# Summation of the adaLN modulation rows in the mLSTM phase moved from VectorE to ScalarE and GpSimd

A Trainium2 kernel in raw Bass, reviewed for correctness before it was run.

## The reference

~~~python
import jax, jax.numpy as jnp
from jax import lax
import numpy as np
D_MODEL = 1024
BATCH = 1
SEQ = 2048
DEPTH = 1
DEC_BATCH = 1
DEC_SEQ = 32
PAST_LEN = 1024
CHUNK = 64
D_MIX = D_MODEL
ML_HEADS = 4
ML_DIM = 128
ML_WIDTH = ML_HEADS * ML_DIM
SB_HEADS = 8
SB_DIM = 64
SB_WIDTH = SB_HEADS * SB_DIM
Q_BLOCK = 128
D_FF = 2816
CONV_W = 3
EPS = 1e-6
SPLIT_SIZES = (ML_WIDTH, ML_WIDTH, ML_WIDTH, ML_WIDTH, ML_HEADS, ML_HEADS, SB_WIDTH, SB_WIDTH, SB_WIDTH)
D_IN = 4 * ML_WIDTH + 2 * ML_HEADS + 3 * SB_WIDTH
kernel_name = "hymba_mlstm_stickbreaking_convffn_step"
def rmsnorm(x, w):
    xf = x.astype(jnp.float32)
    y = xf * lax.rsqrt(jnp.mean(xf * xf, axis=-1, keepdims=True) + EPS)
    return (y * w.astype(jnp.float32)).astype(x.dtype)
def adaln(c, w_ada, b_ada):
    mod = jax.nn.silu(c) @ w_ada + b_ada
    return jnp.split(mod[:, None, :], 6, axis=-1)
def split_proj(proj):
    idx, acc = [], 0
    for s in SPLIT_SIZES[:-1]:
        acc += s
        idx.append(acc)
    return jnp.split(proj, idx, axis=-1)
def mlstm_chunk(state, inp):
    C, n, m = state
    q, k, v, ig, lf = inp
    L = q.shape[2]
    b = jnp.cumsum(lf, axis=-1)
    causal = jnp.tril(jnp.ones((L, L), dtype=bool))
    d_log = jnp.where(causal, b[..., :, None] - b[..., None, :] + ig[..., None, :], -jnp.inf)
    inter = b + m[..., None]
    m_t = jnp.maximum(inter, jnp.max(d_log, axis=-1))
    w_intra = jnp.exp(d_log - m_t[..., None])
    w_inter = jnp.exp(inter - m_t)
    s = jnp.einsum('bhtd,bhsd->bhts', q, k) * w_intra
    num = w_inter[..., None] * jnp.einsum('bhtd,bhde->bhte', q, C) + jnp.einsum('bhts,bhse->bhte', s, v)
    den = w_inter * jnp.einsum('bhtd,bhd->bht', q, n) + jnp.sum(s, axis=-1)
    h = num / jnp.maximum(jnp.abs(den), jnp.exp(-m_t))[..., None]
    b_last = b[..., -1]
    w_k = b_last[..., None] - b + ig
    m_new = jnp.maximum(b_last + m, jnp.max(w_k, axis=-1))
    decay = jnp.exp(b_last + m - m_new)
    wk = jnp.exp(w_k - m_new[..., None])
    C_new = decay[..., None, None] * C + jnp.einsum('bhs,bhsd,bhse->bhde', wk, k, v)
    n_new = decay[..., None] * n + jnp.einsum('bhs,bhsd->bhd', wk, k)
    return (C_new, n_new, m_new), h
def mlstm_prompt(q, k, v, ig, lf):
    B, H, T, _ = q.shape
    nc = T // CHUNK
    def to_chunks(t):
        return jnp.moveaxis(t.reshape(t.shape[:2] + (nc, CHUNK) + t.shape[3:]), 2, 0)
    init = (jnp.zeros((B, H, ML_DIM, ML_DIM), jnp.float32),
            jnp.zeros((B, H, ML_DIM), jnp.float32),
            jnp.zeros((B, H), jnp.float32))
    state, h = lax.scan(mlstm_chunk, init, (to_chunks(q), to_chunks(k), to_chunks(v), to_chunks(ig), to_chunks(lf)))
    h = jnp.moveaxis(h, 0, 2).reshape(B, H, T, ML_DIM)
    return h, state
def stick_breaking_block(q, k, v, q_pos, k_pos):
    z = jnp.einsum('bhtd,bhsd->bhts', q, k).astype(jnp.float32) * (SB_DIM ** -0.5)
    mask = k_pos[None, :] < q_pos[:, None]
    log_beta = jnp.where(mask, jax.nn.log_sigmoid(z), -jnp.inf)
    log_1m = jnp.where(mask, jax.nn.log_sigmoid(-z), 0.0)
    rest = lax.cumsum(log_1m, axis=3, reverse=True) - log_1m
    a = jnp.exp(log_beta + rest)
    return jnp.einsum('bhts,bhsd->bhtd', a.astype(v.dtype), v)
def sb_prompt(q, k, v):
    B, H, T, d = q.shape
    nb = T // Q_BLOCK
    qb = jnp.moveaxis(q.reshape(B, H, nb, Q_BLOCK, d), 2, 0)
    k_pos = jnp.arange(T)
    def one_block(args):
        q_blk, start = args
        return stick_breaking_block(q_blk, k, v, start + jnp.arange(Q_BLOCK), k_pos)
    o = lax.map(one_block, (qb, jnp.arange(nb) * Q_BLOCK))
    return jnp.moveaxis(o, 0, 2).reshape(B, H, T, d)
def conv_ffn(h, conv_state, w_up, w_conv, b_conv, w_down):
    u = h @ w_up
    T = u.shape[1]
    padded = jnp.concatenate([conv_state.astype(u.dtype), u], axis=1)
    uc = sum(padded[:, j:j + T] * w_conv[j] for j in range(CONV_W)) + b_conv
    a, g = jnp.split(uc, 2, axis=-1)
    out = (jax.nn.silu(a) * g) @ w_down
    return out, padded[:, -(CONV_W - 1):]
def trunk_layer(x, c, p, ml_state=None, k_past=None, v_past=None, conv_state=None):
    B, T, _ = x.shape
    sh1, sc1, g1, sh2, sc2, g2 = adaln(c, p['w_ada'], p['b_ada'])
    h = rmsnorm(x, p['norm1_w']) * (1 + sc1) + sh1
    mq, mk, mv, mo, mi, mf, sq, sk, sv = split_proj(h @ p['w_in'])
    def heads(t, nh):
        return t.reshape(B, T, nh, -1).transpose(0, 2, 1, 3).astype(jnp.float32)
    q_a = heads(mq, ML_HEADS)
    k_a = heads(mk, ML_HEADS) * (ML_DIM ** -0.5)
    v_a = heads(mv, ML_HEADS)
    ig = (mi + p['b_ig']).astype(jnp.float32).transpose(0, 2, 1)
    lf = jax.nn.log_sigmoid((mf + p['b_fg']).astype(jnp.float32)).transpose(0, 2, 1)
    if ml_state is None:
        h_cell, ml_new = mlstm_prompt(q_a, k_a, v_a, ig, lf)
    else:
        st = tuple(s.astype(jnp.float32) for s in ml_state)
        ml_new, h_cell = mlstm_chunk(st, (q_a, k_a, v_a, ig, lf))
    h_cell = rmsnorm(h_cell.transpose(0, 2, 1, 3), p['ml_norm_w']).reshape(B, T, ML_WIDTH).astype(x.dtype)
    y_a = h_cell * jax.nn.sigmoid(mo)
    q_b = rmsnorm(sq.reshape(B, T, SB_HEADS, SB_DIM), p['sb_q_norm_w'])
    k_rows = rmsnorm(sk.reshape(B, T, SB_HEADS, SB_DIM), p['sb_k_norm_w'])
    v_rows = sv.reshape(B, T, SB_HEADS, SB_DIM)
    if k_past is None:
        o_b = sb_prompt(q_b.transpose(0, 2, 1, 3), k_rows.transpose(0, 2, 1, 3), v_rows.transpose(0, 2, 1, 3))
    else:
        P = k_past.shape[1]
        k_all = jnp.concatenate([k_past.astype(k_rows.dtype), k_rows], axis=1).transpose(0, 2, 1, 3)
        v_all = jnp.concatenate([v_past.astype(v_rows.dtype), v_rows], axis=1).transpose(0, 2, 1, 3)
        o_b = stick_breaking_block(q_b.transpose(0, 2, 1, 3), k_all, v_all, P + jnp.arange(T), jnp.arange(P + T))
    y_b = rmsnorm(o_b.transpose(0, 2, 1, 3).reshape(B, T, SB_WIDTH), p['sb_out_norm_w'])
    mix = jnp.concatenate([y_a, y_b], axis=-1) @ p['w_out']
    x = x + g1 * mix
    h2 = rmsnorm(x, p['norm2_w']) * (1 + sc2) + sh2
    if conv_state is None:
        conv_state = jnp.zeros((B, CONV_W - 1, 2 * D_FF), x.dtype)
    f_out, conv_new = conv_ffn(h2, conv_state, p['w_up'], p['w_conv'], p['b_conv'], p['w_down'])
    x = x + g2 * f_out
    return x, ml_new, k_rows, v_rows, conv_new
def setup_inputs(seed: int = 0) -> dict:
    key = jax.random.key(seed)
    ks = jax.random.split(key, 32)
    nrm = lambda k, shape: jax.random.normal(k, shape, jnp.float32)
    return {
        "x_prompt": nrm(ks[0], (BATCH, SEQ, D_MODEL)),
        "x_sample": nrm(ks[1], (DEC_BATCH, DEC_SEQ, D_MODEL)),
        "c_prompt": nrm(ks[2], (BATCH, D_MODEL)),
        "c_sample": nrm(ks[3], (DEC_BATCH, D_MODEL)),
        "state_mlstm_c": 0.1 * nrm(ks[4], (DEPTH, DEC_BATCH, ML_HEADS, ML_DIM, ML_DIM)),
        "state_mlstm_n": 0.5 * nrm(ks[5], (DEPTH, DEC_BATCH, ML_HEADS, ML_DIM)),
        "state_mlstm_m": 0.5 * nrm(ks[6], (DEPTH, DEC_BATCH, ML_HEADS)),
        "cache_sb_k": nrm(ks[7], (DEPTH, DEC_BATCH, PAST_LEN, SB_HEADS, SB_DIM)),
        "cache_sb_v": nrm(ks[8], (DEPTH, DEC_BATCH, PAST_LEN, SB_HEADS, SB_DIM)),
        "state_ffn_conv": nrm(ks[9], (DEPTH, DEC_BATCH, CONV_W - 1, 2 * D_FF)),
        "w_ada": 0.5 * D_MODEL ** -0.5 * nrm(ks[10], (DEPTH, D_MODEL, 6 * D_MODEL)),
        "b_ada": 0.01 * nrm(ks[11], (DEPTH, 6 * D_MODEL)),
        "norm1_w": 1.0 + 0.02 * nrm(ks[12], (DEPTH, D_MODEL)),
        "w_in": D_MODEL ** -0.5 * nrm(ks[13], (DEPTH, D_MODEL, D_IN)),
        "b_ig": 0.1 * nrm(ks[14], (DEPTH, ML_HEADS)),
        "b_fg": 3.0 + 0.5 * nrm(ks[15], (DEPTH, ML_HEADS)),
        "ml_norm_w": 1.0 + 0.02 * nrm(ks[16], (DEPTH, ML_HEADS, ML_DIM)),
        "sb_q_norm_w": 1.0 + 0.02 * nrm(ks[17], (DEPTH, SB_DIM)),
        "sb_k_norm_w": 1.0 + 0.02 * nrm(ks[18], (DEPTH, SB_DIM)),
        "sb_out_norm_w": 1.0 + 0.02 * nrm(ks[19], (DEPTH, SB_WIDTH)),
        "w_out": D_MIX ** -0.5 * nrm(ks[20], (DEPTH, D_MIX, D_MODEL)),
        "norm2_w": 1.0 + 0.02 * nrm(ks[21], (DEPTH, D_MODEL)),
        "w_up": D_MODEL ** -0.5 * nrm(ks[22], (DEPTH, D_MODEL, 2 * D_FF)),
        "w_conv": CONV_W ** -0.5 * nrm(ks[23], (DEPTH, CONV_W, 2 * D_FF)),
        "b_conv": 0.01 * nrm(ks[24], (DEPTH, 2 * D_FF)),
        "w_down": D_FF ** -0.5 * nrm(ks[25], (DEPTH, D_FF, D_MODEL)),
    }
def reference(x_prompt, x_sample, c_prompt, c_sample, state_mlstm_c, state_mlstm_n, state_mlstm_m,
              cache_sb_k, cache_sb_v, state_ffn_conv, w_ada, b_ada, norm1_w, w_in, b_ig, b_fg,
              ml_norm_w, sb_q_norm_w, sb_k_norm_w, sb_out_norm_w, w_out, norm2_w, w_up, w_conv,
              b_conv, w_down):
    weights = {"w_ada": w_ada, "b_ada": b_ada, "norm1_w": norm1_w, "w_in": w_in, "b_ig": b_ig,
               "b_fg": b_fg, "ml_norm_w": ml_norm_w, "sb_q_norm_w": sb_q_norm_w,
               "sb_k_norm_w": sb_k_norm_w, "sb_out_norm_w": sb_out_norm_w, "w_out": w_out,
               "norm2_w": norm2_w, "w_up": w_up, "w_conv": w_conv, "b_conv": b_conv, "w_down": w_down}
    y_p, y_s = x_prompt, x_sample
    pc, pn, pm, pk, pv, pf = [], [], [], [], [], []
    sc, sn, sm, sk, sv, sf = [], [], [], [], [], []
    for l in range(DEPTH):
        p = {name: w[l] for name, w in weights.items()}
        y_p, (c_new, n_new, m_new), k_new, v_new, f_new = trunk_layer(y_p, c_prompt, p)
        pc.append(c_new); pn.append(n_new); pm.append(m_new); pk.append(k_new); pv.append(v_new); pf.append(f_new)
        y_s, (c_new, n_new, m_new), k_new, v_new, f_new = trunk_layer(
            y_s, c_sample, p, (state_mlstm_c[l], state_mlstm_n[l], state_mlstm_m[l]),
            cache_sb_k[l], cache_sb_v[l], state_ffn_conv[l])
        sc.append(c_new); sn.append(n_new); sm.append(m_new); sk.append(k_new); sv.append(v_new); sf.append(f_new)
    return (y_p, y_s,
            jnp.stack(pc), jnp.stack(pn), jnp.stack(pm), jnp.stack(pk), jnp.stack(pv), jnp.stack(pf),
            jnp.stack(sc), jnp.stack(sn), jnp.stack(sm), jnp.stack(sk), jnp.stack(sv), jnp.stack(sf))
_drawn_inputs = setup_inputs
def setup_inputs(seed=0):
    import zlib
    import numpy as np
    out = dict(_drawn_inputs(seed))
    spreads = {}
    factors = {'cache_sb_k': 4.362,
     'b_fg': 2.693,
     'ml_norm_w': 8.0,
     'sb_q_norm_w': 8.0,
     'sb_k_norm_w': 2.823,
     'sb_out_norm_w': 8.0,
     'norm2_w': 2.784,
     'b_conv': 8.0}
    for name, (base, spread) in spreads.items():
        noise = np.random.default_rng([zlib.crc32(name.encode()), seed]).standard_normal(out[name].shape)
        drawn = base * np.exp(spread * noise) if base else spread * noise
        out[name] = __import__('jax').numpy.asarray(drawn.astype(out[name].dtype))
    for name, factor in factors.items():
        out[name] = (out[name] * factor).astype(out[name].dtype)
    return out
~~~

## The kernel before

This version passed the check below.

Parts that the change does not touch are left out, as marked.

~~~python
from contextlib import ExitStack
import numpy as np
import concourse.bass as bass
from concourse import mybir
F32 = mybir.dt.float32
F32R = mybir.dt.float32r
ACT = mybir.ActivationFunctionType
ALU = mybir.AluOpType
AX = mybir.AxisListType
P = 128
D = 1024
KD = D // P
SEQ, DEC, PAST = 2048, 32, 1024
NPT = SEQ // P
NT = NPT + 1
TOK = NT * P
MH, MD = 4, 128
SH, SD = 8, 64
W5 = 512
FF = 2816
NF = FF // P
EPS = 1e-6
FAR = -1e30
NPB = PAST // P
NMOD = 2 * KD
# ... lines 26 to 37 left out
class Kernel:
# ... lines 39 to 41 left out
    def sem(self, name):
        self.nsem += 1
        self.own.append(self.nc.alloc_semaphore(f"{name}_{self.nsem}"))
# ... lines 45 to 54 left out
    def scratch(self, name, shape, dt=F32):
        self.d[name] = self.nc.dram_tensor(name, shape, dt, kind="Internal").ap()
        return self.d[name]
def sbuf(nc, ctx, name, shape, dt=F32):
    return ctx.enter_context(nc.sbuf_tensor(name, shape, dt))
def psum(nc, ctx, name, shape):
    return ctx.enter_context(nc.psum_tensor(name, shape, F32))
# ... lines 62 to 81 left out
def front(k, c, gc, dec, firstK, firstQ):
    nc, d = k.nc, k.d
    NG, NN = 7, 2
    ORDER = (0, 1, 2, 3, 5, 6, 4)
    G0 = ORDER.index(5)
    FIRST = G0 * NT
    NQ = NG * KD
    NR, NW, NS, NB, NX = 2, 12, 3, 4, 3
    AHEAD = NW - KD
    BY_ACT = 4
    HN = MH * NT
    last = NT - 1
    END = (NG * NT - 1) % NS
# ... lines 95 to 123 left out
    with ExitStack() as s:
# ... lines 125 to 151 left out
        R = psum(nc, s, "pR", [P, 4, W5])
# ... lines 153 to 167 left out
        GH, UH, UL, GL = rounded(0), rounded(1), rounded(2), rounded(5)
# ... lines 169 to 200 left out
        def _(sp):
# ... lines 202 to 259 left out
            for n in range(NS):
                sp.wait_ge(stored[n], 16 * (len(range(n, NG * NT, NS)) - int(n == END)))
            sp.wait_ge(first_head_in, 16 * 6)
        @block.scalar
        def _(act):
# ... lines 265 to 293 left out
            def take(n):
# ... lines 295 to 301 left out
                if t < last:
                    nc.scalar.activation(stage[:, n % NS], acc[:, n % NB],
                                         ACT.Sigmoid if ORDER[g] == 4 else ACT.Copy).then_inc(taken, 1)
                    return
                copy(stage[:, n % NS], acc[:, n % NB]).then_inc(sample_copied, 1)
# ... lines 307 to 544 left out
        def _(pool):
            g_ = nc.gpsimd
            def split_low(q):
                pool.wait_ge(w_high, q + 1)
                g_.tensor_tensor(shaped(q, weight(q, 1)), raw_at(q), shaped(q, weight(q, 0)).bitcast(F32),
                                 ALU.subtract).then_inc(w_low, 1)
            def low(t):
                pool.wait_ge(h_high, t + 1)
                to = hL[:, :, tok(t)] if t < NPT else hH[:, :, SEQ + DEC:SEQ + 2 * DEC]
# ... lines 554 to 731 left out
def attention(k, c, firstK, firstQ, nx, front_stored):
    nc, d = k.nc, k.d
    W4, NPB1 = 4, NPB + 1
    PROMPT, SAMPLE, KEYS, QUERIES = range(4)
# ... lines 736 to 744 left out
    N = len(items)
    scored = [n for n in range(N) if items[n][0] in (PROMPT, SAMPLE)]
    rank = {n: m for m, n in enumerate(scored)}
    M = len(scored)
# ... lines 749 to 769 left out
    NZ, NX, RB, RS, RA, RC, RO = 3, 2, 4, 8, 8, 4, 4
# ... lines 771 to 781 left out
    with ExitStack() as s:
        Q = sbuf(nc, s, "aq", [P, 2, 2, SEQ], F32R)
        K = sbuf(nc, s, "ak", [P, 2, SEQ], F32R)
        V = sbuf(nc, s, "av", [P, 2, NPT, SD])
        B = sbuf(nc, s, "aB", [P, RB, W5])
        S = sbuf(nc, s, "aS", [P, RS, W5])
        C = sbuf(nc, s, "aC", [P, RC, SEQ + 1])
        A = sbuf(nc, s, "aA", [P, RA, W5])
# ... lines 790 to 797 left out
        OT = sbuf(nc, s, "aOT", [P, 2, 2 * P])
        halves = sbuf(nc, s, "ahalves", [P, SD])
        blank = sbuf(nc, s, "bblank", [P, W5])
        Z = psum(nc, s, "a_z", [P, NZ, W5])
        X = psum(nc, s, "a_x", [P, NX, W5])
        O = psum(nc, s, "a_out", [P, 2, W5])
# ... lines 804 to 843 left out
        def _(sp):
# ... lines 845 to 912 left out
            for n in range(RO):
                sp.wait_ge(stored[n], 16 * SH * NPT // RO - 32 * int(n == RO - 1))
            sp.wait_ge(sample_stored, 16 * 9)
            sp.wait_ge(next_in, 16 * 10)
# ... lines 917 to 934 left out
        def _(act):
# ... lines 936 to 946 left out
            def copy_out(n, m):
# ... lines 948 to 957 left out
                if 0 in rows:
                    e = rows.index(0)
                    one, other = slice(e * P, (e + 1) * P), slice((1 - e) * P, (2 - e) * P)
                    nc.scalar.activation(to[0:SD, one], at[0:SD, one], ACT.Copy).then_inc(out_copied, 1)
                    nc.scalar.activation(to[:, other], at[:, other], ACT.Copy).then_inc(out_copied, 1)
                else:
                    nc.scalar.activation(to, at, ACT.Copy).then_inc(out_copied, 2)
            for n in steps:
                scores(passing, n + 2)
# ... lines 967 to 1006 left out
        def _(pool):
            nc.gpsimd.memset(C[:, :, SEQ:], 1.0).then_inc(edge_set, 1)
            nc.gpsimd.memset(qs[:], 0.0).then_inc(sample_set, 1)
            nc.gpsimd.memset(blank[:], 0.0).then_inc(sample_set, 1)
            nc.gpsimd.tensor_copy(far_s[:], c["far_r"][:, 0:DEC].bitcast(F32).unsqueeze(1).to_broadcast([P, 4, DEC])
                                  ).then_inc(sample_set, 1)
            def set_next(i):
                own, sel = nx["mheads"], nc.gpsimd.affine_select
                if i == 0:
                    nc.gpsimd.memset(own[:], 0.0).then_inc(next_set, 1)
                elif i in (1, 2):
                    pool.wait_ge(next_set, i)
                    sel(out=own[:], in_=own[:], compare_op=ALU.not_equal, fill=1.0, base=-MH * (i - 1),
                        pattern=[[-1, MH], [0, P]], channel_multiplier=1).then_inc(next_set, 1)
                elif i == 3:
                    pool.wait_ge(next_set, 3)
                    nc.gpsimd.tensor_copy(nx["mRU"][:], own[:].unsqueeze(1).to_broadcast([2 * MH + 2, 2, MH, P])).then_inc(next_set, 1)
                elif i == 4:
                    nc.gpsimd.tensor_scalar(nx["mLG"][:], blank[0:2 * MH + 2, 0:2 * P].rearrange("p (u t) -> p u t", t=P), 1.0, None,
                                            ALU.add).then_inc(next_set, 1)
                elif i == 5:
                    nc.gpsimd.memset(nx["mVI"][:], 1.0).then_inc(next_set, 1)
            for m, n in enumerate(scored):
                buf, a, b = left(n)
                pool.wait_ge(left_ready, m + 1)
                pool.wait_ge(stop_ready, m + 1)
                at = part(S, RS, n)
                nc.gpsimd.tensor_tensor(at, at, buf[:, a + 1:b + 1], ALU.mult).then_inc(w_ready, 1)
                if items[n][0] == PROMPT and items[n][1] == SH - 3 and top(n):
                    set_next(items[n][2])
        @block.tensor
        def _(pe):
# ... lines 1039 to 1079 left out
            def av(n, m):
# ... lines 1081 to 1090 left out
                at = side(n) * P
                for j, b in enumerate(blocks(n)):
                    if kind == PROMPT:
                        e = b % 2
# ... lines 1095 to 1105 left out
            def turn_out(n, m):
                kind, h, i, g = items[n]
                if not ends(n) or kind != PROMPT:
                    return
                p = prompt_duo(n)
                pe.wait_ge(out_copied, 2 * p + 2)
                if p == 0:
                    pe.wait_ge(nought_set, 2)
                for e, row_ in enumerate(duos[h][names[both(n)][2]]):
                    used = slice(0, SD if row_ == 0 else P)
                    mm = nc.tensor.matmul(O[:, both(n) % 2, 2 * P + e * SD:2 * P + (e + 1) * SD], OT[used, p % 2, e * P:(e + 1) * P],
# ... lines 1117 to 1125 left out
def mlstm_output_ffn(k, c, gc, dec, nx, o_rows_stored):
    nc, d = k.nc, k.d
    MA = MD + 1
    qkv_in = [k.sem("qkv_loaded0"), k.sem("qkv_loaded1")]
    ug_in = [k.sem("ug_loaded0"), k.sem("ug_loaded1")]
    stored = [k.sem("h_stored0"), k.sem("h_stored1")]
    (ones_ready, state_in, k_scaled, q_weighted, v_ready, vw_ready, turned, q_taken, k_taken, qw_taken, d_ready, s_ready,
     dm_ready, w_ready, sw_ready, num_ready, u_ready, decayed, c_ready, dn_ready, ab_ready, fl_ready, rd_ready, h_ready,
     c_stored) = k.sems(
        "ones_ready", "state_loaded", "k_scaled", "q_weighted", "v_ready", "v_weighted", "qk_turned", "q_taken", "k_taken",
        "qw_taken", "exponent_ready", "scores_ready", "exponent_masked", "weights_ready", "scores_weighted",
        "numerator_ready", "update_ready", "memory_decayed", "memory_ready", "den_ready", "den_abs", "den_floored",
        "den_inverse", "h_ready", "memory_stored")
    w_in = [k.sem("w_ada_loaded0"), k.sem("w_ada_loaded1")]
    wo_in = [k.sem("w_out_loaded0"), k.sem("w_out_loaded1")]
    wo_high, wo_low = k.sems("w_out_high", "w_out_low")
    bias_in, mod_psum, mod_ready, mod_turned, mod_row, mod_stored, plus_one, scale_ready = k.sems(
        "bias_loaded", "mod_summed", "mod_ready", "mod_turned", "mod_row_ready", "mod_stored", "scale_plus_one", "scale_ready")
    parts_joined, down_joined = k.sems("sample_parts_joined", "down_parts_joined")
    NM = 6 * KD - NMOD
    thirds = ((0, 86), (86, 172), (172, 2 * P))
    y_in = [k.sem(f"tile_loaded{n}") for n in range(4)]
    res_in = [k.sem("residual_loaded0"), k.sem("residual_loaded1")]
    x1_stored = [k.sem("x1_stored0"), k.sem("x1_stored1")]
    h2_stored = [k.sem("h2_stored0"), k.sem("h2_stored1")]
    (squared, root_ready, inverse_ready, x1_scaled, x1_turned, h2_act, h2_dve) = k.sems(
        "x1_squared", "x1_root", "x1_inverse", "x1_scaled", "x1_turned", "h2_act_part", "h2_dve_part")
    BY_ACT = 4
    (gate_in, rows_in, summed, std_ready, rstd_ready, normed, weighted, y_ready, y_turned,
# ... lines 1155 to 1157 left out
    NV = 5
    WT = (SEQ + DEC) // NV
    KH = KD // 2
    WIDE, NARROW = 3 * WT, 2 * WT
    LATE = SEQ - WIDE
    NU = 2 + WIDE
    NR = 6
    ND = 2 * NT
    SWITCH = NT
    WIDE_STORES = 32
    NARROW_STORES = 48
# ... lines 1169 to 1196 left out
    SLOT = 2 * KH * WT * 4
    TILE = 2 * NF * P
    HEAD, SLOTS, SUMS, U_AT, STD, LEFT, TAIL = 2272, 28896, 122080, 142560, 156416, 183040, 207616
    with ExitStack() as s:
# ... lines 1201 to 1216 left out
        V = placed(nc, "fV", HEAD, [P, 2, WIDE])
# ... lines 1218 to 1223 left out
        U = placed(nc, "fU", U_AT, [P, 2, NU])
        E = placed(nc, "fE", U_AT + 10016, [P, WT])
# ... lines 1226 to 1230 left out
        row_places = [(1, STD + TILE * 4), (3, HEAD + 2 * WIDE * 4), *((3, SLOTS + n * SLOT) for n in range(1, 7))]
        rows = [placed(nc, f"drows{m}", at, [P, n, 2, W5], F32R) for m, (n, at) in enumerate(row_places)]
        rows_plain = [placed(nc, f"drows_plain{m}", at, [P, n, 2, W5]) for m, (n, at) in enumerate(row_places)]
        ring = placed(nc, "dring", SLOTS, [P, NR, W5])
        res2 = placed(nc, "dx", HEAD, [P, 2, W5])
# ... lines 1236 to 1264 left out
        wa = sbuf(nc, s, "mwa", [P, 2, KD, 2 * P])
        mod_rows = sbuf(nc, s, "mmod_rows", [2, NM * P])
        x, LG, RU, VI = (nx[name] for name in ("mx", "mLG", "mRU", "mVI"))
        sbuf(nc, s, "mx_room", [P, 2, 3, MH, MD])
        sbuf(nc, s, "mLG_room", [2, 2, MH, P])
        sbuf(nc, s, "mRU_room", [2 * MH + 2, 2, MH, P])
        ks = sbuf(nc, s, "mks", [P, 2, MH, MD])
        qw = sbuf(nc, s, "mqw", [P, 2, MH, MD])
        sbuf(nc, s, "mVI_room", [P, 2, MH, MA])
        VU = sbuf(nc, s, "mVU", [P, 2, MH, MA])
        T = sbuf(nc, s, "mT", [P, 2, 3, MH, P])
        DM = sbuf(nc, s, "mDM", [P, MH, P])
        WX = sbuf(nc, s, "mWX", [P, MH, P])
        SW = sbuf(nc, s, "mSW", [P, 2, MH, P])
        C = [sbuf(nc, s, "mC0", [P, MH, MA]), sbuf(nc, s, "mC1", [P, MH, MA])]
        dn = sbuf(nc, s, "mdn", [P, 4, MH])
        H = sbuf(nc, s, "mH", [P, 2, MH, MD])
        block = s.enter_context(nc.Block())
        pairs = lambda ap: ap[:, :, 0:2 * MA].rearrange("p b (h e) -> p b h e", e=MA)
        heads = lambda ap: ap.rearrange("p (b h) e -> p b h e", b=2)
        per_head = lambda col, n: col.unsqueeze(2).to_broadcast([P, MH, n])
        def chunks(eng, before, slot, after):
            before((0, 0, 0))
            for t in range(2):
                slot((t, t, 0), (t + 1, 1 - t, t))
            with eng.Fori(1, NPT // 2 - 1) as i:
                slot((2 * i, 0, i), (2 * i + 1, 1, i))
                slot((2 * i + 1, 1, i), (2 * i + 2, 0, i + 1))
            for t in range(NPT - 2, NPT):
                slot((t, t % 2, t // 2), (t + 1, (t + 1) % 2, (t + 1) // 2))
            after((NPT, 0, NPT // 2))
        sample = lambda i: int(isinstance(i.t, int) and i.t == NPT)
        first = lambda i: isinstance(i.t, int) and i.t == 0
        final = Turn(NPT, NPT % 4, NPT // 4)
        def modulated(i, kk):
            return c["A2"][:, kk, sample(i):sample(i) + 1], c["mod"][:, 3 * KD + kk, sample(i):sample(i) + 1]
# ... lines 1301 to 1308 left out
        f1, f2, g1, g2 = (raw[:, j, a * KH:(a + 1) * KH] for j in range(2) for a in range(2))
        fixed = lambda g: isinstance(g, int)
        F, G = range(2)
        def place_of(kk):
# ... lines 1313 to 1328 left out
        def _(sp):
# ... lines 1330 to 1356 left out
            def load_up(i, j):
                sp.dma_start(raw[:, j], d["w_up"].rearrange("(q p) n -> p q n", p=P)
                             [:, :, bass.ds(j * FF + i * P, P)]).then_inc(raw_in[j], 16)
            def next_up(g, i):
                sp.wait_ge(w_low[F], g + 1)
# ... lines 1362 to 1365 left out
            def load_second(g, i):
                sp.wait_ge(w_low[G], g + 1)
                sp.dma_start(raw[:, G, KH:KD], d["w_up"].rearrange("(q p) n -> p q n", p=P)
                             [:, KH:KD, bass.ds(FF + i * P, P)]).then_inc(raw_in[G], 16)
            def store_sums(i):
                own = bass.ds(i, 1)
# ... lines 1372 to 1388 left out
            def store_narrow(i):
                sp.wait_ge(act_ready, NF + i + 1)
                own = bass.ds(i, 1)
                full, rest = divmod(WIDE, P)
                at = P - rest
# ... lines 1394 to 1420 left out
            def weights(t, u, r):
                at_least(sp, mod_psum, t - 1)
                sp.dma_start(wa[:, u], d["w_ada"].rearrange("(k p) n -> p k n", p=P)
                             [:, :, bass.ds(t * 2 * P + NMOD * P, 2 * P)]).then_inc(w_in[u], 16)
                sp.dma_start(wL_plain[:, bass.ds(t, 1)].rearrange("p o n -> p (o n)"),
                             d["w_out"].rearrange("(k p) n -> k p n", p=P)[bass.ds(r, 1), :, u * W5:(u + 1) * W5]
                             .rearrange("o p n -> (o p) n")).then_inc(wo_in[u], 16)
            weights(0, 0, 0)
            sp.dma_start(mod_rows[:], d["b_ada"][:, NMOD * P:].to_broadcast([2, NM * P])).then_inc(bias_in, 16)
            sp.dma_start(C[1][:], d["c_init"]).then_inc(state_in, 16)
            for t in range(2, 4):
                body(t, t % 2, t // 2)
            with sp.Fori(2, NPT // 2) as i:
                body(2 * i, 0, i)
                body(2 * i + 1, 1, i)
            body(NPT, 0, NPT // 2)
            sp.dma_start(wrow[:], d["y_norms"]).then_inc(rows_in, 16)
            sp.wait_ge(*o_rows_stored)
            for t in range(3):
                sp.wait_ge(stored[t % 2], 16 * (t // 2) + 16)
                load(Turn(t, t, 0))
            sp.wait_ge(mod_row, NPT)
            sp.dma_start(d["mods"], mod_rows[:]).then_inc(mod_stored, 16)
            sp.wait_ge(vw_ready, NT)
            sp.wait_ge(d_ready, NT)
            sp.wait_ge(turned, NT)
            residual(Turn(0, 0, 0))
            sp.wait_ge(mod_stored, 16)
            sp.wait_ge(mod_turned, 1)
            for n in range(2):
                src = d["mods"][n:n + 1, (2 * KD - NMOD) * P:(3 * KD - NMOD) * P]
                sp.dma_start(gate[:, n], src.to_broadcast([P, D])).then_inc(gate_in, 16)
            sp.wait_ge(c_ready, NT)
            for t in range(2):
# ... lines 1455 to 1543 left out
            load_x(ND - 1)
            sp.wait_ge(ends_stored, 32)
        @block.gpsimd
        def _(pool):
            def first_low_half(j):
                pool.wait_ge(w_high[j], 1)
                nc.gpsimd.tensor_tensor(upL[:, j], raw[:, j], upH[:, j].bitcast(F32), ALU.subtract).then_inc(w_low[j], 1)
            def store_y(n):
                w, b = act_of(n)[1], n % 2
                pool.wait_ge(out_ready, n + 1)
                pool.dma_start(d["y_out"][tok(n % NT), cols(n)], y2[:, b]).then_inc(y_stored[b], 16)
            nc.gpsimd.memset(C[0][:], 0.0).then_inc(ones_ready, 1)
            def body(t, u, r, first):
                pool.wait_ge(h_ready, t + 1)
                pool.dma_start(d["h_d"][tok(t), :], H[:, u].rearrange("p h e -> p (h e)")).then_inc(stored[u], 16)
                if not (isinstance(t, int) and t == NPT):
                    pool.wait_ge(wo_high, t + 1)
                    at = bass.ds(t, 1)
                    nc.gpsimd.tensor_tensor(halves(wL)[:, at], wL_plain[:, at], halves(wH)[:, at].bitcast(F32),
                                            ALU.subtract).then_inc(wo_low, 1)
            tiles(pool, body)
            def store(i):
                pool.wait_ge(x1_ready, i.t + 1)
                pool.dma_start(d["x1_d"][tok(i.t), :], mix[:, i.u]).then_inc(x1_stored[i.u], 16)
                if not first(i):
                    store_h2(i.ahead(-1))
                if isinstance(i.t, int) and i.t == NPT - 4:
                    first_low_half(F)
                    first_low_half(G)
            def store_h2(i):
                pool.wait_ge(h2_act, i.t + 1)
                pool.wait_ge(h2_dve, i.t + 1)
                pool.dma_start(d["h2_d"][:, :, tok(i.t)], h2[:, i.u]).then_inc(h2_stored[i.u], 16)
            turns_of_four(pool, store)
# ... lines 1578 to 1580 left out
            for kk in range(0, NF, 2):
                pool.wait_ge(second_high, kk + 1)
                top, low = row(kk)
                nc.gpsimd.tensor_tensor(low, ring[:, kk % NR], top.bitcast(F32), ALU.subtract).then_inc(second_low[0], 1)
            for n in range(SWITCH - 1, ND):
                store_y(n)
# ... lines 1587 to 1589 left out
        def _(act):
            def spread(i):
                act.wait_ge(y_in[i.j], 48 * i.q + 48)
                at_least(act, rstd_ready, i.t - 3)
                for h in range(MH + 1):
                    span = slice(h * MD, (h + 1) * MD) if h < MH else slice(W5, D)
                    op = nc.scalar.activation(sq[:, span], y[:, i.j, span], ACT.Square, accum_out=st[:, i.j, 0, h:h + 1])
                op.then_inc(summed, 1)
                act.wait_ge(summed, i.t + 1)
# ... lines 1599 to 1601 left out
            def high(i):
                act.wait_ge(y_turned, i.t + 1)
                at_least(act, mix_ready, i.t - 1)
                nc.scalar.activation(yH[:, i.u], yT[:].rearrange("p (j e) -> p j e", e=P), ACT.Copy).then_inc(y_high, 1)
            def squares(i):
                act.wait_ge(x1_ready, i.t + 1)
# ... lines 1608 to 1612 left out
            def scale_rows(i):
                act.wait_ge(inverse_ready, i.t + 1)
                at_least(act, x1_turned, i.t - 1)
                nc.scalar.activation(xn[:, i.u], mix[:, i.u], ACT.Copy, scale=xst[:, i.u, 2:3]).then_inc(x1_scaled, 1)
            def shift(i):
                act.wait_ge(x1_turned, i.t + 1)
# ... lines 1619 to 1623 left out
            def tile_slot(i):
# ... lines 1625 to 1635 left out
                if isinstance(i.t, int) and i.t == NPT - 3:
                    act.wait_ge(h_in, 16)
                    nc.scalar.activation(stdH, std_plain[:], ACT.Copy).then_inc(h_high, 1)
            copy = lambda to, at: nc.scalar.activation(to, at, ACT.Copy)
            def high_half(j, g, narrow=False):
# ... lines 1641 to 1680 left out
            def take_c21(g, at):
                act.wait_ge(done["P4"], g + 1)
                if not (fixed(g) and g == 0):
                    act.wait_ge(conv_done, 2 * g)
                copy(U[:, G, at:at + WT], bank_b).then_inc(g_taken, 1)
            def take_sf(g):
                act.wait_ge(done["SF"], g + 1)
                if not (fixed(g) and g == 0):
                    act.wait_ge(conv_done, 2 * g - 1)
                copy(U[:, F, 2:2 + WT], bank_sf).then_inc(f_taken, 1)
            def take_sg(g):
                act.wait_ge(done["SG"], g + 1)
                if not (fixed(g) and g == 0):
                    act.wait_ge(conv_done, 2 * g)
                copy(U[:, G, 2:2 + WT], bank_sg).then_inc(g_taken, 1)
# ... lines 1696 to 1718 left out
                take_c11(g, 2)
                high_half(F, g + 1, True)
                take_c21(g, 2)
                high_half(G, g + 1, True)
            def first_high(kk):
                act.wait_ge(*first_row_in(kk))
                copy(row(kk)[0], row_plain(kk)).then_inc(row_high, 1)
            def act_high(n):
                at, w, t = act_of(n)
                act.wait_ge(act_in[n % 3], 16 * (n // 3) + 16)
                copy(at[:, 0, :, 0:w], acts_plain[n % 3][:, 1, :, 0:w]).then_inc(a_high, 1)
            act.preload_act_table_set("natural_log_exp_and_others")
            def split_w(t, u, r):
                act.wait_ge(wo_in[u], 16 * r + 16)
                at = bass.ds(t, 1)
                nc.scalar.activation(halves(wH)[:, at], wL_plain[:, at], ACT.Copy).then_inc(wo_high, 1)
            def body(t, u, r, first):
                at_least(act, qkv_in[u], 48 * r)
                if not first:
                    act.wait_ge(turned, t - 1)
                    act.wait_ge(u_ready, t - 1)
                nc.scalar.activation(ks[:, u], x[:, u, 1], ACT.Copy, scale=MD ** -0.5).then_inc(k_scaled, 1)
                nc.scalar.activation(VI[:, u, :, 0:MD], x[:, u, 2], ACT.Copy).then_inc(v_ready, 1)
                if not (isinstance(t, int) and t == 0):
                    split_w(t - 1, 1 - u, r - 1 + u)
                act.wait_ge(turned, t + 1)
                nc.scalar.activation(T[:, u, 1], pT[:, 1].rearrange("p (h e) -> p h e", e=P), ACT.Copy).then_inc(qw_taken, 1)
                nc.scalar.activation(T[:, u, 0], pT[:, 0].rearrange("p (h e) -> p h e", e=P), ACT.Copy).then_inc(q_taken, 1)
                act.wait_ge(dm_ready, t + 1)
                at_least(act, sw_ready, t)
                nc.scalar.activation(WX[:], DM[:], ACT.Exp).then_inc(w_ready, 1)
            tiles(act, body)
            for t in range(3):
                spread(Turn(t, t, 0))
            for t in range(2):
                high(Turn(t, t, 0))
            turns_of_four(act, tile_slot)
            act.wait_ge(blocks_in, 16)
            act.wait_ge(mix_ready, NT)
            high_block(B11, blocks[:, 0:KH, 0:WT])
            high_t(T1, 1)
            high_sum(0, 0)
            high_t(T2, 2)
            high_sum(1, 0)
            shift(final)
# ... lines 1764 to 1860 left out
        def _(dve):
            v = nc.vector
            def norm(i):
# ... lines 1864 to 1874 left out
                v.tensor_tensor(y_[:, 0:W5], y_[:, 0:W5], o[:, i.j], ALU.mult).then_inc(y_ready, 1)
            def low(i):
                dve.wait_ge(y_high, i.t + 1)
                at_least(dve, mix_ready, i.t - 1)
# ... lines 1879 to 1925 left out
            def modulation():
                dve.wait_ge(mod_turned, 1)
                v.tensor_copy(c["mod"][:, 3 * KD:5 * KD], pm[:, 0:4 * KD].rearrange("p (j c) -> p j c", c=2)).then_inc(mod_ready, 1)
                dve.wait_ge(mod_ready, 1)
                v.tensor_scalar(c["A2"][:], c["mod"][:, 4 * KD:5 * KD, :], 1.0, None, ALU.add).then_inc(plus_one, 1)
# ... lines 1931 to 2070 left out
            gates = lambda t: gc[:, bass.ds(t, 1)].rearrange("p o q h -> p (o q) h")
            def weigh_q(chunk):
                t, u, r = chunk
                at_least(dve, qkv_in[u], 48 * r)
                at_least(dve, turned, t - 1)
                v.tensor_tensor(qw[:, u], x[:, u, 0], per_head(gates(t)[:, 0], MD), ALU.mult).then_inc(q_weighted, 1)
            def prepare(chunk):
                t, u, r = chunk
                g = gates(t)
                dve.wait_ge(v_ready, t + 1)
# ... lines 2081 to 2085 left out
                v.tensor_copy(T[:, u, 2], pT[:, 2].rearrange("p (h e) -> p h e", e=P)).then_inc(k_taken, 1)
            def weigh(chunk):
                t, u, r = chunk
                dve.wait_ge(s_ready, t + 1)
                dve.wait_ge(w_ready, t + 1)
                v.tensor_tensor(SW[:, u], pS[:].rearrange("p (h e) -> p h e", e=P), WX[:], ALU.mult).then_inc(sw_ready, 1)
            def memory(t):
                return C[1] if isinstance(t, int) and t == NPT else C[0]
            def decay(chunk):
                t, u, r = chunk
                state = memory(t)
                dve.wait_ge(num_ready, t + 1)
                if isinstance(t, int) and t == NPT:
                    dve.wait_ge(state_in, 16)
                v.tensor_tensor(state[:], state[:], dec[:, bass.ds(t, 1)].rearrange("p o h -> p (o h)").unsqueeze(2)
                                .to_broadcast([P, MH, MA]), ALU.mult).then_inc(decayed, 1)
            def finish(chunk):
                t, u, r = chunk
                g, state = gates(t), memory(t)
                dve.wait_ge(u_ready, t + 1)
# ... lines 2106 to 2111 left out
                                       op1=ALU.max).then_inc(ab_ready, 1)
                dve.wait_ge(ab_ready, t + 1)
                v.tensor_tensor(dn[:, 2], dn[:, 1], g[:, 2], ALU.max).then_inc(fl_ready, 1)
                dve.wait_ge(fl_ready, t + 1)
                v.reciprocal(dn[:, 3], dn[:, 2]).then_inc(rd_ready, 1)
                dve.wait_ge(rd_ready, t + 1)
                at_least(dve, stored[u], 16 * r)
                if isinstance(t, int) and t == 0:
                    dve.wait_ge(*o_rows_stored)
                v.tensor_tensor(heads(H[:, u]), num[:, :, :, 0:MD],
                                dn[:, 3].rearrange("p (b h) -> p b h", b=2).unsqueeze(3).to_broadcast([P, 2, 2, MD]),
                                ALU.mult).then_inc(h_ready, 1)
            def modulation_row(t):
                if isinstance(t, int) and t == 0:
                    dve.wait_ge(bias_in, 16)
                dve.wait_ge(mod_psum, t + 1)
                for e, (a, b) in enumerate(thirds):
                    span = bass.ds(t * 2 * P + a, b - a)
                    op = v.tensor_tensor(mod_rows[:, span], pm[32 * e:32 * e + 2, a:b], mod_rows[:, span], ALU.add)
                op.then_inc(mod_row, 1)
            def slot(chunk, nxt):
                prepare(nxt)
                if not (isinstance(chunk[0], int) and chunk[0] == 0):
                    modulation_row(chunk[0] - 1)
                t, u, r = nxt
                if not (isinstance(t, int) and t == NPT):
                    weigh_q((t + 1, 1 - u, r + u))
                decay(chunk)
                weigh(nxt)
                finish(chunk)
            def first_norms():
                dve.wait_ge(rows_in, 16)
                for t in range(2):
                    norm(Turn(t, t, 0))
            weigh_q((0, 0, 0))
            weigh_q((1, 1, 0))
            chunks(dve, lambda i: (prepare(i), weigh(i)), slot,
                   lambda i: (modulation_row(NPT - 1), first_norms(), low(Turn(0, 0, 0)), decay(i), finish(i)))
            modulation()
            low(Turn(1, 1, 0))
            turns_of_four(dve, tile_slot)
            b_first = (blocks[:, 0:KH, 0:WT], blocks[:, KH:KD, 0:WT], blocks[:, KH:KD, WT:])
            second = slice(KH, KD)
            dve.wait_ge(t_ready, 1)
            v.tensor_tensor(plain(T2), b_first[2], plain(T1), ALU.subtract).then_inc(t_ready, 1)
            for u in range(2):
                dve.wait_ge(x1_stored[u], 16 * len(range(u, NT, 2)))
            low_block(B11, b_first[0], 1)
            sum_one(0)
            low_t(T1, 1, 2)
# ... lines 2162 to 2283 left out
        def _(pe):
# ... lines 2285 to 2403 left out
            def down(n):
# ... lines 2405 to 2407 left out
                for kk in range(NF):
                    if n == 0:
                        pe.wait_ge(row_low, kk + 1)
                    if n == SWITCH:
                        pe.wait_ge(second_low[kk % 2], kk // 2 + 1)
                    top, low = row(kk)
                    rows = 2 * DEC if t == NPT else P
                    passes = ((0, top), (0, low)) if t == NPT else ((0, top), (1, top), (0, low))
                    for m, (l, r) in enumerate(passes):
                        mm = nc.tensor.matmul(down_acc[0:rows, n % 2], at[:, l, kk, 0:rows], r, start=(kk == 0 and m == 0),
                                              stop=(kk == NF - 1 and m == len(passes) - 1))
                    if n == SWITCH - 1 and kk < NF - 1:
                        mm.then_inc(w_used, 1)
                mm.then_inc(down_done, 1)
            def turn(chunk):
                t, u, r = chunk
                at_least(pe, ug_in[u], 32 * r)
                at_least(pe, dm_ready, t)
                t_.matmul(pD[:], LG[:, u], RU[:, u].rearrange("p h e -> p (h e)"), start=True, stop=True).then_inc(d_ready, 1)
                pe.wait_ge(k_scaled, t + 1)
                pe.wait_ge(q_weighted, t + 1)
                at_least(pe, c_ready, t - 1)
                at_least(pe, q_taken, t)
                for n, src in enumerate((x[:, u, 0], qw[:, u], ks[:, u])):
                    for h in range(MH):
                        mm = t_.transpose(pT[:, n, h * P:(h + 1) * P], src[:, h], c["ident"][:])
                mm.then_inc(turned, 1)
            def modulate(chunk):
                t, u, r = chunk
                pe.wait_ge(w_in[u], 16 * r + 16)
                at_least(pe, mod_row, t)
                for kk in range(KD):
                    for e, (a, b) in enumerate(thirds):
                        mm = t_.matmul(pm[32 * e:32 * e + 2, a:b], c["silu_c"][:, kk, :], wa[:, u, kk, a:b], start=(kk == 0),
                                       stop=(kk == KD - 1))
                mm.then_inc(mod_psum, 1)
            def scores(chunk):
                t, u, r = chunk
                pe.wait_ge(q_taken, t + 1)
                pe.wait_ge(k_taken, t + 1)
                at_least(pe, sw_ready, t)
                for h in range(MH):
                    mm = t_.matmul(pS[:, h * P:(h + 1) * P], T[:, u, 2, h], T[:, u, 0, h], start=(h == 0), stop=True,
                                   skip_group_check=True)
                mm.then_inc(s_ready, 1)
            def numerator(chunk):
                t, u, r = chunk
                last = isinstance(t, int) and t == NPT
                state = C[1] if last else C[0]
                pe.wait_ge(qw_taken, t + 1)
                at_least(pe, h_ready, t)
                if last:
                    pe.wait_ge(state_in, 16)
                elif isinstance(t, int) and t == 0:
                    pe.wait_ge(ones_ready, 1)
                at_least(pe, c_ready, t)
# ... lines 2464 to 2470 left out
                mm.then_inc(num_ready, 1)
            def update(chunk):
                t, u, r = chunk
                pe.wait_ge(vw_ready, t + 1)
                if not (isinstance(t, int) and t == NPT):
                    pe.wait_ge(qw_taken, t + 2)
                    pe.wait_ge(k_taken, t + 2)
                for h in range(MH):
                    mm = t_.matmul(pT[:, 1 + h // 2, (h % 2) * MA:(h % 2 + 1) * MA], ks[:, u, h], VU[:, u, h],
                                   start=(h % 2 == 0), stop=True, skip_group_check=True)
                mm.then_inc(u_ready, 1)
            def slot(chunk, nxt):
                turn(nxt)
                numerator(chunk)
                scores(nxt)
                update(chunk)
                modulate(chunk)
            chunks(pe, lambda i: (turn(i), scores(i)), slot, lambda i: (numerator(i), update(i)))
            pe.wait_ge(dm_ready, NT)
            pe.wait_ge(sw_ready, NT)
            turn_y(Turn(0, 0, 0))
            pe.wait_ge(mod_row, NPT)
            for j in range(2 * KD):
                at = (3 * KD - NMOD + j) * P
                mm = t_.transpose(pm[:, 2 * j:2 * j + 2], mod_rows[:, at:at + P], c["ident"][0:2, 0:2])
            mm.then_inc(mod_turned, 1)
            turn_y(Turn(1, 1, 0))
            turns_of_four(pe, tile_slot)
            pe.wait_ge(h_low, 1)
            std_f(0)
            std_g(0)
            turn_x1(final)
            pe.wait_ge(gated, NT)
            for bank in (bank_b, bank_c):
# ... lines 2505 to 2521 left out
def build(nc, dram):
    with ExitStack() as ctx:
# ... lines 2524 to 2540 left out
        gc = sbuf(nc, ctx, "gate_cols", [P, NT, 3, MH])
        dec = sbuf(nc, ctx, "decay", [P, NT, MH])
        firstK = placed(nc, "afirst_k", 139264, [P, 2 * W5], F32R)
        firstQ = placed(nc, "afirst_q", 139264 + 4096, [P, 2, 2 * W5], F32R)
# ... lines 2545 to 2555 left out
OUTS = {
# ... lines 2557 to 2608 left out
def kernel(**inputs):
# ... lines 2610 to 2613 left out
    dram = {n: nc.dram_tensor(n, a.shape, mybir.dt.from_np(a.dtype), kind="ExternalInput").ap() for n, a in arrays.items()}
    for n, shape in OUTS.items():
        dram[n] = nc.dram_tensor(n, shape, F32, kind="ExternalOutput").ap()
# ... lines 2617 to 2620 left out
~~~

## The change

The change takes the per-tile addition of the modulation product and its bias off VectorE, which is busy with the mLSTM cell. ScalarE copies each finished 256-column piece from the PSUM bank `pm` into a two-slot SBUF buffer `row_part`. GpSimd, which cannot read PSUM, then adds that slot into `mod_rows`. A new semaphore `mod_copied` frees the PSUM bank for the next product. `mod_row` starts with two credits from a memset, so it also serves as the slot-free count.

~~~diff
--- before.py
+++ after.py
@@ -1138,8 +1138,9 @@
         "den_inverse", "h_ready", "memory_stored")
     w_in = [k.sem("w_ada_loaded0"), k.sem("w_ada_loaded1")]
     wo_in = [k.sem("w_out_loaded0"), k.sem("w_out_loaded1")]
     wo_high, wo_low = k.sems("w_out_high", "w_out_low")
+    mod_copied = k.sem("mod_copied")
     bias_in, mod_psum, mod_ready, mod_turned, mod_row, mod_stored, plus_one, scale_ready = k.sems(
         "bias_loaded", "mod_summed", "mod_ready", "mod_turned", "mod_row_ready", "mod_stored", "scale_plus_one", "scale_ready")
     parts_joined, down_joined = k.sems("sample_parts_joined", "down_parts_joined")
     NM = 6 * KD - NMOD
@@ -1278,8 +1279,9 @@
         SW = sbuf(nc, s, "mSW", [P, 2, MH, P])
         C = [sbuf(nc, s, "mC0", [P, MH, MA]), sbuf(nc, s, "mC1", [P, MH, MA])]
         dn = sbuf(nc, s, "mdn", [P, 4, MH])
         H = sbuf(nc, s, "mH", [P, 2, MH, MD])
+        row_part = sbuf(nc, s, "mrow_part", [2, 2, 2 * P])
         block = s.enter_context(nc.Block())
         pairs = lambda ap: ap[:, :, 0:2 * MA].rearrange("p b (h e) -> p b h e", e=MA)
         heads = lambda ap: ap.rearrange("p (b h) e -> p b h e", b=2)
         per_head = lambda col, n: col.unsqueeze(2).to_broadcast([P, MH, n])
@@ -1438,9 +1440,9 @@
             sp.wait_ge(*o_rows_stored)
             for t in range(3):
                 sp.wait_ge(stored[t % 2], 16 * (t // 2) + 16)
                 load(Turn(t, t, 0))
-            sp.wait_ge(mod_row, NPT)
+            sp.wait_ge(mod_row, NPT + 2)
             sp.dma_start(d["mods"], mod_rows[:]).then_inc(mod_stored, 16)
             sp.wait_ge(vw_ready, NT)
             sp.wait_ge(d_ready, NT)
             sp.wait_ge(turned, NT)
@@ -1552,17 +1554,27 @@
                 w, b = act_of(n)[1], n % 2
                 pool.wait_ge(out_ready, n + 1)
                 pool.dma_start(d["y_out"][tok(n % NT), cols(n)], y2[:, b]).then_inc(y_stored[b], 16)
             nc.gpsimd.memset(C[0][:], 0.0).then_inc(ones_ready, 1)
+            nc.gpsimd.memset(row_part[:], 0.0).then_inc(mod_row, 2)
+            def modulation_row(t, u):
+                pool.wait_ge(mod_copied, t + 1)
+                if isinstance(t, int) and t == 0:
+                    pool.wait_ge(bias_in, 16)
+                span = bass.ds(t * 2 * P, 2 * P)
+                nc.gpsimd.tensor_tensor(mod_rows[:, span], row_part[:, u], mod_rows[:, span], ALU.add).then_inc(mod_row, 1)
             def body(t, u, r, first):
+                if not (isinstance(t, int) and t < 2):
+                    modulation_row(t - 2, u)
                 pool.wait_ge(h_ready, t + 1)
                 pool.dma_start(d["h_d"][tok(t), :], H[:, u].rearrange("p h e -> p (h e)")).then_inc(stored[u], 16)
                 if not (isinstance(t, int) and t == NPT):
                     pool.wait_ge(wo_high, t + 1)
                     at = bass.ds(t, 1)
                     nc.gpsimd.tensor_tensor(halves(wL)[:, at], wL_plain[:, at], halves(wH)[:, at].bitcast(F32),
                                             ALU.subtract).then_inc(wo_low, 1)
             tiles(pool, body)
+            modulation_row(NPT - 1, 1)
             def store(i):
                 pool.wait_ge(x1_ready, i.t + 1)
                 pool.dma_start(d["x1_d"][tok(i.t), :], mix[:, i.u]).then_inc(x1_stored[i.u], 16)
                 if not first(i):
@@ -1727,8 +1739,14 @@
                 at, w, t = act_of(n)
                 act.wait_ge(act_in[n % 3], 16 * (n // 3) + 16)
                 copy(at[:, 0, :, 0:w], acts_plain[n % 3][:, 1, :, 0:w]).then_inc(a_high, 1)
             act.preload_act_table_set("natural_log_exp_and_others")
+            def modulation_row(t, u):
+                act.wait_ge(mod_psum, t + 1)
+                act.wait_ge(mod_row, t + 1)
+                for e, (a, b) in enumerate(thirds):
+                    op = nc.scalar.activation(row_part[:, u, a:b], pm[32 * e:32 * e + 2, a:b], ACT.Copy)
+                op.then_inc(mod_copied, 1)
             def split_w(t, u, r):
                 act.wait_ge(wo_in[u], 16 * r + 16)
                 at = bass.ds(t, 1)
                 nc.scalar.activation(halves(wH)[:, at], wL_plain[:, at], ACT.Copy).then_inc(wo_high, 1)
@@ -1740,15 +1758,18 @@
                 nc.scalar.activation(ks[:, u], x[:, u, 1], ACT.Copy, scale=MD ** -0.5).then_inc(k_scaled, 1)
                 nc.scalar.activation(VI[:, u, :, 0:MD], x[:, u, 2], ACT.Copy).then_inc(v_ready, 1)
                 if not (isinstance(t, int) and t == 0):
                     split_w(t - 1, 1 - u, r - 1 + u)
+                if not (isinstance(t, int) and t < 2):
+                    modulation_row(t - 2, u)
                 act.wait_ge(turned, t + 1)
                 nc.scalar.activation(T[:, u, 1], pT[:, 1].rearrange("p (h e) -> p h e", e=P), ACT.Copy).then_inc(qw_taken, 1)
                 nc.scalar.activation(T[:, u, 0], pT[:, 0].rearrange("p (h e) -> p h e", e=P), ACT.Copy).then_inc(q_taken, 1)
                 act.wait_ge(dm_ready, t + 1)
                 at_least(act, sw_ready, t)
                 nc.scalar.activation(WX[:], DM[:], ACT.Exp).then_inc(w_ready, 1)
             tiles(act, body)
+            modulation_row(NPT - 1, 1)
             for t in range(3):
                 spread(Turn(t, t, 0))
             for t in range(2):
                 high(Turn(t, t, 0))
@@ -2120,20 +2141,10 @@
                     dve.wait_ge(*o_rows_stored)
                 v.tensor_tensor(heads(H[:, u]), num[:, :, :, 0:MD],
                                 dn[:, 3].rearrange("p (b h) -> p b h", b=2).unsqueeze(3).to_broadcast([P, 2, 2, MD]),
                                 ALU.mult).then_inc(h_ready, 1)
-            def modulation_row(t):
-                if isinstance(t, int) and t == 0:
-                    dve.wait_ge(bias_in, 16)
-                dve.wait_ge(mod_psum, t + 1)
-                for e, (a, b) in enumerate(thirds):
-                    span = bass.ds(t * 2 * P + a, b - a)
-                    op = v.tensor_tensor(mod_rows[:, span], pm[32 * e:32 * e + 2, a:b], mod_rows[:, span], ALU.add)
-                op.then_inc(mod_row, 1)
             def slot(chunk, nxt):
                 prepare(nxt)
-                if not (isinstance(chunk[0], int) and chunk[0] == 0):
-                    modulation_row(chunk[0] - 1)
                 t, u, r = nxt
                 if not (isinstance(t, int) and t == NPT):
                     weigh_q((t + 1, 1 - u, r + u))
                 decay(chunk)
@@ -2145,9 +2156,9 @@
                     norm(Turn(t, t, 0))
             weigh_q((0, 0, 0))
             weigh_q((1, 1, 0))
             chunks(dve, lambda i: (prepare(i), weigh(i)), slot,
-                   lambda i: (modulation_row(NPT - 1), first_norms(), low(Turn(0, 0, 0)), decay(i), finish(i)))
+                   lambda i: (first_norms(), low(Turn(0, 0, 0)), decay(i), finish(i)))
             modulation()
             low(Turn(1, 1, 0))
             turns_of_four(dve, tile_slot)
             b_first = (blocks[:, 0:KH, 0:WT], blocks[:, KH:KD, 0:WT], blocks[:, KH:KD, WT:])
@@ -2434,9 +2445,9 @@
                 mm.then_inc(turned, 1)
             def modulate(chunk):
                 t, u, r = chunk
                 pe.wait_ge(w_in[u], 16 * r + 16)
-                at_least(pe, mod_row, t)
+                at_least(pe, mod_copied, t)
                 for kk in range(KD):
                     for e, (a, b) in enumerate(thirds):
                         mm = t_.matmul(pm[32 * e:32 * e + 2, a:b], c["silu_c"][:, kk, :], wa[:, u, kk, a:b], start=(kk == 0),
                                        stop=(kk == KD - 1))
@@ -2488,9 +2499,9 @@
             chunks(pe, lambda i: (turn(i), scores(i)), slot, lambda i: (numerator(i), update(i)))
             pe.wait_ge(dm_ready, NT)
             pe.wait_ge(sw_ready, NT)
             turn_y(Turn(0, 0, 0))
-            pe.wait_ge(mod_row, NPT)
+            pe.wait_ge(mod_row, NPT + 2)
             for j in range(2 * KD):
                 at = (3 * KD - NMOD + j) * P
                 mm = t_.transpose(pm[:, 2 * j:2 * j + 2], mod_rows[:, at:at + P], c["ident"][0:2, 0:2])
             mm.then_inc(mod_turned, 1)
~~~

## The check

The check is the build for the chip, then a run in the instruction-level simulator with its race detector on. The run must end, and the outputs must be finite and agree with the reference within bounds. The ways it can end:

A. it passes
B. a data race: two accesses to the same memory (SBUF, PSUM or DRAM) that nothing orders, a PSUM bank conflict among them
C. a semaphore race: a wait that different increments can meet, or an increment or clear that is not ordered with a wait and can change what the wait sees
D. deadlock or hang: instructions wait on each other for ever, whether the build finds the cycle, the simulator stops, or the run times out
E. NaN or inf turns up in an output or on the way
F. wrong values: finite, but they differ from the reference by more than the check allows
G. a read of memory that was never written or still holds another tile's data, or an access out of bounds
H. the build refuses the kernel: no space, an operand or instruction that the hardware rules do not allow, or a check of the builder such as low-precision accumulation
I. the chip stops the program with an error

## The review, before the run

**Bias load into `mod_rows` (least trusted).** SP writes all of `mod_rows` by DMA: `sp.dma_start(mod_rows[:], d["b_ada"]...).then_inc(bias_in, 16)`. The only consumer wait is the one moved to GpSimd: `if isinstance(t, int) and t == 0: pool.wait_ge(bias_in, 16)`.

- In the old VectorE code, row 0 came from `slot` with `chunk[0] == 1`. `chunks` unrolls that slot in Python, so `t` was the integer 0 and the wait was emitted.
- Now row 0 comes from `body` at tile 2 as `modulation_row(t - 2, u)`.
- `tiles` is not shown. Its `(t, u, r, first)` signature, the waits under `if not first` and the shape of `chunks` all suggest tiles 0 and 1 as integers, a `Fori` from 1 for tiles 2 to 15, then integer `NPT`.
- In that case `t - 2` at tile 2 is the loop expression `2*i - 2`. The `isinstance` test is false when the body is traced, so no `bias_in` wait is emitted. The integer calls that remain are rows 14 and 15, which do not match `t == 0`.

No other wait names this DMA's semaphore. Row 0 waits on `mod_copied`, which follows `mod_psum`, which follows `w_in[0]`. That semaphore belongs to a different DMA. The Trainium skill's DMA page says completion is not FIFO per issuing engine, and this neighbour was issued before the bias load, so its semaphore proves nothing about that load. GpSimd's read and write of `mod_rows[:, span]` would then follow no wait on the bias write's own semaphore. In simulated time the bias has probably landed, so values would look right, but a race detector should object.

**`row_part` slots.** The memset raises `mod_row` to 2.
- ScalarE row t waits for `mod_row >= t + 1`. Rows 0 and 1 pass on the memset, and row 2 needs 3, which is GpSimd's row 0. Row 15 needs 16, which is rows 0 to 13.
- Row `t - 2` uses slot `u = t % 2`, and the tail call `modulation_row(NPT - 1, 1)` matches.
- The final count is 2 + 16 = 18, which is `NPT + 2` in both the SP and PE waits. Safe.

**`pm` bank.** PE overwrites it in `modulate(t)` after `mod_copied >= t`, and ScalarE reads it after `mod_psum >= t + 1`. The final transposes wait for `mod_row >= 18`, which implies every copy. VectorE no longer reads `pm` here until `mod_turned`. Safe.

**Deadlock.**
- ScalarE body t+1 waits for `modulate(t-1)`, the end of PE slot t-1. It has already issued `ks` and `VI` for t+1.
- `modulate(t-1)` needs the copy of row t-2, which is in ScalarE body t.
- At the tail, GpSimd row 15 follows `h_ready >= 17`. VectorE reaches that through `low(Turn(0, 0, 0))`, which needs ScalarE's `high` of tile 0, behind its row 15 copy, and PE's `turn_y(0)`, placed before PE's `mod_row` wait.
- SP's loads of tiles 0 to 2 and `wrow` precede its `mod_row` wait. No cycle found.

**Completion order on ScalarE.** Only the third copy increments `mod_copied`. `spread` already uses this pattern on the same engine.

**Rules and numerics.**
- GpSimd touches only SBUF. The PSUM skill page forbids it PSUM, and the ScalarE copy respects that.
- Inputs at partitions 0, 32 and 64 with output at partition 0 match the old VectorE operands.
- An fp32 Copy followed by an fp32 add gives the same sum.
- An increment of 2 is already used in `copy_out`.

**Placement of `row_part`.** It takes 2048 bytes right after `H`. `H` has a first-write guard, `dve.wait_ge(*o_rows_stored)`, which suggests that attention's last output rows are still being stored from addresses there. The memset at GpSimd's start has no such guard. If those rows, or a `placed` tensor, reach past the end of `H`, that is a second race. If space is full, the build refuses. The omitted addresses leave this open.

Chances: A 0.26, B 0.62, C 0.02, D 0.03, E 0.01, F 0.02, G 0.01, H 0.03, I 0.00.

Forecast: B.

## The result

The version failed with a semaphore race.

~~~text
SemaphoreRace: Pool (I-24470) clears semaphore 139:bias_loaded_174 from 16 to 0 but is not ordered after these increments of it, which may then land after it:
  SP (I-16405) (incremented it to 16)
~~~

## The repair

A later version passed the same check. Against the failing version:

~~~diff
--- before.py
+++ after.py
@@ -1550,22 +1550,21 @@
             def first_low_half(j):
                 pool.wait_ge(w_high[j], 1)
                 nc.gpsimd.tensor_tensor(upL[:, j], raw[:, j], upH[:, j].bitcast(F32), ALU.subtract).then_inc(w_low[j], 1)
             def store_y(n):
                 w, b = act_of(n)[1], n % 2
                 pool.wait_ge(out_ready, n + 1)
                 pool.dma_start(d["y_out"][tok(n % NT), cols(n)], y2[:, b]).then_inc(y_stored[b], 16)
             nc.gpsimd.memset(C[0][:], 0.0).then_inc(ones_ready, 1)
             nc.gpsimd.memset(row_part[:], 0.0).then_inc(mod_row, 2)
+            pool.wait_ge(bias_in, 16)
             def modulation_row(t, u):
                 pool.wait_ge(mod_copied, t + 1)
-                if isinstance(t, int) and t == 0:
-                    pool.wait_ge(bias_in, 16)
                 span = bass.ds(t * 2 * P, 2 * P)
                 nc.gpsimd.tensor_tensor(mod_rows[:, span], row_part[:, u], mod_rows[:, span], ALU.add).then_inc(mod_row, 1)
             def body(t, u, r, first):
                 if not (isinstance(t, int) and t < 2):
                     modulation_row(t - 2, u)
                 pool.wait_ge(h_ready, t + 1)
                 pool.dma_start(d["h_d"][tok(t), :], H[:, u].rearrange("p h e -> p (h e)")).then_inc(stored[u], 16)
                 if not (isinstance(t, int) and t == NPT):
                     pool.wait_ge(wo_high, t + 1)
~~~

## Why

The fault is a wait that is no longer emitted. SP loads the bias with `sp.dma_start(mod_rows[:], d["b_ada"][:, NMOD * P:].to_broadcast([2, NM * P])).then_inc(bias_in, 16)`. In the code shown, only `modulation_row` waits on that semaphore.

Before the change the wait sat on VectorE under `if isinstance(t, int) and t == 0:`. `chunks` unrolls its first two slots with `for t in range(2)`. The slot with `chunk[0] == 1` called `modulation_row(chunk[0] - 1)` with the Python integer 0, so the wait was traced.

The change copied the guard to GpSimd but moved the call into `body`, under `if not (isinstance(t, int) and t < 2): modulation_row(t - 2, u)`. Row 0 now belongs to tile 2. If `tiles` runs tile 2 inside a loop, `t - 2` is a loop expression, `isinstance(t, int)` is false and the branch is dropped. The other integer rows cannot equal 0: row 14 if tile 16 is traced as an integer, and row 15 from `modulation_row(NPT - 1, 1)`. The body of `tiles` is not shown. The tool message fits this reading, since an integer 0 would have put `pool.wait_ge(bias_in, 16)` into the Pool stream.

With no wait left, nothing in the code shown orders the +16 before Pool's later work. The message says so for the clear: Pool "clears semaphore 139:bias_loaded_174 from 16 to 0 but is not ordered after these increments of it". The value was already 16, so in this run the load had landed by the time of the clear. The other chains do not help for the +16. `mod_copied` follows `mod_psum`, which follows `w_in`, the semaphore of other DMAs. The code of the clear is not shown.

The repair puts `pool.wait_ge(bias_in, 16)` unconditionally before `modulation_row` is defined and deletes the guarded pair. The wait is now traced once, ahead of every add in Pool's program order. The adds therefore follow the bias load, and so does the later clear on Pool.

This is a cure for the reported fault, because Pool now waits for the +16 before it clears the semaphore. It stands after both memsets, so `ones_ready` and the first two credits of `mod_row` are not delayed. Deleting the guarded lines changes nothing further, since the new wait covers them. The `row_part` buffer, the credit scheme and the `mod_copied` handshake are untouched by the repair, and that version passed.

The same missing wait leaves GpSimd's read and write of `mod_rows` with no wait on the DMA's own semaphore. Why the tool reported the semaphore and not that memory access is not settled by the message.

## On a chip

On a chip, an increment landing after the clear would leave the semaphore non-zero. The load has two tiles of work in which to land before row 0's add, and more before the clear, so a visible failure is unlikely; no chip run is shown.

## The review in hindsight

The review named the cause and chose another letter. It found that `if isinstance(t, int) and t == 0: pool.wait_ge(bias_in, 16)` would not be traced for row 0, inferred the loop form of `tiles`, and ruled out the neighbouring DMA's semaphore. It also expected the bias to have landed in simulated time before row 0's add; the clear "from 16 to 0" shows only that it had landed before the clear.

It was right that "a race detector should object"; the step that went wrong is the choice of race, B at 0.62 and C at 0.02. It weighed only the bytes of `mod_rows` and did not ask what becomes of a semaphore with no wait left. If nothing else orders that semaphore's increment, as for this DMA, no engine is ordered after it, and a later clear can race with it. `self.own.append(self.nc.alloc_semaphore(f"{name}_{self.nsem}"))` shows that the kernel keeps a list of its semaphores, a hint that they are handled as a group later. The definition of C also names an unordered clear.

The remaining doubt about the placement of `row_part` did not materialise. The repaired version passed with that buffer unchanged.

## What to carry to other kernels

When a guarded wait moves to another engine or another loop, check that the guard is still true when the code is traced. A test such as `isinstance(t, int) and t == 0` silently drops its wait when the matching trip moves into a hardware loop. Count the waits left on each semaphore after the move: one with an increment and no wait can endanger both the data it guards and a later clear. For a one-time load, check that the engine that uses the data waits for it on a path that is traced whatever form the loop takes, as in the repair.
